# A change to a kernel

A Trainium2 kernel in raw Bass. Each change is traced through the code before it is run; then its result is given, and at the end why.

## The inputs

From the reference program:

~~~python
D_MODEL = 2048
BATCH = 1
SEQ = 256
DEPTH = 1
CHUNK = 64
EPS = 1e-6
MIX_WIDTH = D_MODEL
SSD_HEAD_DIM = 64
SSD_INNER = MIX_WIDTH // 2
SSD_HEADS = SSD_INNER // SSD_HEAD_DIM
SSD_GROUPS = 2
SSD_STATE = 128
SSD_CONV = 4
SSD_CONV_DIM = SSD_INNER + 2 * SSD_GROUPS * SSD_STATE
FOX_HEAD_DIM = 64
FOX_INNER = MIX_WIDTH - SSD_INNER
FOX_HEADS = FOX_INNER // FOX_HEAD_DIM
Q_BLOCK = 128
PEER_HEADS = 8
PEER_N_KEYS = 128
PEER_N_EXPERTS = PEER_N_KEYS * PEER_N_KEYS
PEER_KEY_DIM = 256
PEER_TOPK = 16
PEER_TOKEN_BLOCK = 128
IN_SPLITS = (SSD_INNER, SSD_CONV_DIM, SSD_HEADS, FOX_INNER, FOX_INNER, FOX_INNER, FOX_HEADS)
IN_PROJ_DIM = sum(IN_SPLITS)
N_MEM = 256
HEAD_DIM = 128
N_ATTN_HEADS = 8
ATTN_WIDTH = N_ATTN_HEADS * HEAD_DIM
CONV_CH = D_MODEL // 2
MIX_WIDTH_2 = ATTN_WIDTH + CONV_CH
IN_WIDTH = 3 * ATTN_WIDTH + 2 * CONV_CH
CONV_K = 31
MOBA_BLOCK = 256
MOBA_TOPK = 3
Q_CHUNK = 64
N_BUCKETS = 32
MAX_DISTANCE = 2048
N_CROSS_HEADS = 4
CROSS_HEAD_DIM = 128
def setup_inputs(seed=0):
    out = dict(first_inputs(seed))
    for name, value in second_inputs(seed + 1).items():
        if name != "x":
            out[name + "_2"] = value
    return out
def setup_inputs(seed=0):
    import zlib
    import numpy as np
    out = dict(_drawn_inputs(seed))
    spreads = {}
    factors = {'g_mix_2': 5.426,
     'conv_b_2': 3.152,
     'conv_ln_g_2': 5.822,
     'conv_ln_b_2': 6.466,
     'g_cross_2': 8.0,
     'g_mem_2': 8.0,
     'g_mlp_2': 9.465,
     'g_final_2': 7.911}
    for name, (base, spread) in spreads.items():
        noise = np.random.default_rng([zlib.crc32(name.encode()), seed]).standard_normal(out[name].shape)
        drawn = base * np.exp(spread * noise) if base else spread * noise
        out[name] = __import__('jax').numpy.asarray(drawn.astype(out[name].dtype))
    for name, factor in factors.items():
        out[name] = (out[name] * factor).astype(out[name].dtype)
    return out
~~~

## The kernel

This version passes the check below. Parts that the changes do not touch are left out, as marked.

~~~python
import numpy as np
import concourse.bass as bass
from concourse import mybir
from concourse.alu_op_type import AluOpType as ALU
from contextlib import ExitStack
F32 = mybir.dt.float32
F32R = mybir.dt.float32r
U32 = mybir.dt.uint32
ACT = mybir.ActivationFunctionType
AX = mybir.AxisListType
P = 128
D = 2048
T = 256
TT = T // P
KT = D // P
UNIT = 2048
EPS = 1e-6
RAW = 4
SPLIT = 2
NEG = -3.0e38
SSD_INNER, SSD_HEADS, SSD_CONV, XBC_TILES, Z_TILES = 1024, 16, 4, 12, 8
FOX_HEADS = 16
PEER_HEADS, PEER_KEYS, TOPK = 8, 128, 16
PICKS = PEER_HEADS * TOPK
TBLOCK, TBLOCKS = 32, T // 32
ATTN_HEADS, CONV_TILES, CONV_K, CROSS_HEADS = 8, 8, 31, 4
BUCKETS, REL = 32, 2 * T - 1
FF_ROUNDS = 4
PEER_ROUNDS = 8
STREAM = [("xbc", "F", 12), ("v1", "R", 8), ("z", "F", 8), ("qk1", "F", 16), ("out1", "R", 16), ("wq", "F", 16)]
for _r in range(PEER_ROUNDS):
    STREAM += [(f"u{_r}", "F", 16), (f"e{_r}", "R", 16)]
STREAM += [("in2", "F", 32), ("v2", "R", 8), ("out2", "R", 16),
# ... lines 34 to 39 stand in the diff
    UNIT0[_name], ROUND0[_name] = _u, _g
    _u += _n
    _g += {"F": _n // 4, "R": _n // 8, "C": 1, "O": 2}[_kind]
UNITS = _u
COLS = {}
_c = 0
for _name, _n in [("ln1", KT), ("gmix", KT), ("gcross", KT), ("gmem", KT), ("gmlp", KT),
                  ("cw1", XBC_TILES * SSD_CONV), ("cb1", XBC_TILES), ("nw1", Z_TILES), ("dskip", Z_TILES),
                  ("cw2", CONV_K * CONV_TILES), ("cb2", CONV_TILES), ("lg2", CONV_TILES), ("lb2", CONV_TILES)]:
    COLS[_name] = (_c, _c + _n)
    _c += _n
NCOLS = _c
CONSTS = {}
_c = 0
for _name, _n in [("ident", P), ("tri", P), ("ones", P), ("ntri", P), ("gt", P), ("flip", P),
                  ("mask", 2 * P), ("iota", P)]:
    CONSTS[_name] = (_c, _c + _n)
    _c += _n
NCONST = _c
class Steps:
    def __init__(self, eng, sem):
        self.eng, self.sem, self.n, self.loops = eng, sem, 0, []
    def did(self, inst):
        inst.then_inc(self.sem, 1)
        self.n += 1
    def wait(self):
# ... lines 66 to 83 left out
def build(nc, x_in, mem_in, stream, cols_in, consts_in, rows_in, wide_in, wdtf_in, keys_in,
          rel_in, onehot_in, out):
    ctx = ExitStack()
    with ctx:
# ... lines 88 to 90 left out
        def sb(name, shape, dt=F32):
            size = int(np.prod(shape[1:])) * 4
# ... lines 93 to 105 left out
        a2 = [sb("a2_hi", [P, KT, T], F32R), sb("a2_lo", [P, KT, T], F32R)]
# ... lines 107 to 127 left out
        v1 = at("v1", [P, TT, 1024], F32, work_at + 36864)
# ... lines 129 to 177 left out
        bank = [psum(f"bank{i}") for i in range(8)]
# ... lines 179 to 181 left out
        mm_done = sem("mm_done")
        bank_free = sem("bank_free")
# ... lines 184 to 222 left out
        at_tc = sem("at_tc")
        at_o = sem("at_o")
        at_oc = sem("at_oc")
        resid = sem("resid")
        s_wide = sem("s_wide")
# ... lines 228 to 258 left out
        cv_copied = sem("cv_copied")
        in1_copied = sem("in1_copied")
        in2_copied = sem("in2_copied")
        wq_copied = sem("wq_copied")
        mix_free = sem("mix_free")
        s_out = sem("s_out")
        fin = sem("fin")
        gates_d = nc.dram_tensor("gates_scratch", (TBLOCKS, P, PEER_KEYS * TBLOCK), F32, kind="Internal").ap()
        rel_d = nc.dram_tensor("rel_scratch", (ATTN_HEADS, 512), F32, kind="Internal").ap()
        NORMS = ["ln1", "ln2", "lnf", "gmix", "gmem", "gcross", "gmlp", "final"]
        NQ = {n: i for i, n in enumerate(NORMS)}
        BUILDS = ["ln1", "ln2"] + [f"u{r}" for r in range(1, PEER_ROUNDS)] + ["gmix", "gmem", "gcross", "gmlp"]
        BUILDS += [f"up{r}" for r in range(FF_ROUNDS)]
        BQ = {n: 16 * i for i, n in enumerate(BUILDS)}
        TRQ = {n: 16 * i for i, n in enumerate(n for n in BUILDS if n[0] != "u")}
        RU, RB, RT = 32, 24, 16
        HEAD0 = {"fox": 0, "moba": FOX_HEADS, "cross": FOX_HEADS + ATTN_HEADS}
        CAUSAL = dict(segs=[(0, P), (P, 2 * P)], turns=[(0, 0), (P, P), (2 * P, 2 * P)],
                      pv=[(0, 0, 2 * P, 0), (1, 2 * P, P, P)], width=3 * P)
        FULL = dict(segs=[(0, 2 * P), (2 * P, 2 * P)], turns=[(0, 0), (2 * P, P), (P, 2 * P), (3 * P, 3 * P)],
                    pv=[(0, 0, 2 * P, 0), (1, 2 * P, 2 * P, 0)], width=4 * P)
        FOX = dict(CAUSAL, name="fox", heads=FOX_HEADS, d=64, masked=True, p=fox_p, slots=4, t=fox_t,
                   s_banks=[4], o_banks=[7, 5], heads_out=2, kt=Z_TILES)
        MOBA = dict(CAUSAL, name="moba", heads=ATTN_HEADS, d=P, masked=True, p=moba_p, slots=3, t=moba_t,
                    s_banks=[4, 5], o_banks=[7], heads_out=1, kt=0)
# ... lines 284 to 290 stand in the diff
        block = ctx.enter_context(nc.Block())
        @block.sync
        def _(sp_eng):
            eng = nc.sync
            for tt in range(TT):
                eng.dma_start(x[:, tt, :], x_in[tt * P:(tt + 1) * P, :]).then_inc(s_x, 16)
            for j in range(RAW):
                eng.dma_start(raw[:, j, :], stream[j, :, :]).then_inc(raw_full[j], 16)
            with eng.Fori(1, UNITS // RAW) as g:
                for j in range(RAW):
                    eng.wait_ge(split_done, g * RAW + (j - RAW + 1))
                    eng.dma_start(raw[:, j, :], stream[bass.ds(g * RAW + j, 1), :, :].rearrange("a p n -> p (a n)"))\
                        .then_inc(raw_full[j], 16)
            for tt in range(TT):
                eng.wait_ge(fin, tt + 1)
                eng.dma_start(out[tt * P:(tt + 1) * P, :], x[:, tt, :]).then_inc(s_out, 16)
            eng.wait_ge(s_out, 32)
        @block.gpsimd
        def _(pool):
            eng = nc.gpsimd
            own = Steps(eng, pool_own)
            eng.dma_start(consts[:, :], consts_in).then_inc(s_small, 16)
            eng.dma_start(cols[:, :], cols_in).then_inc(s_small, 16)
            eng.dma_start(rows[:, :], rows_in.partition_broadcast(P)).then_inc(s_small, 16)
            eng.dma_start(wdtf[:, :, :], wdtf_in).then_inc(s_small, 16)
            own.do(eng.memset(stat[:, 12:14], -0.5))
            def rsqrt(name):
                eng.wait_ge(sq_done, TT * (NQ[name] + 1))
# ... lines 319 to 325 stand in the diff
            eng.dma_start(keys[:, :, :], keys_in).then_inc(s_keys, 16)
            def load_gates(r, g):
                src = gates_d[:, :, bass.ds(lin(0, (r, 16 * TBLOCK), (g, 4 * TBLOCK)), 4 * TBLOCK)]
                eng.dma_start(gbuf[:, bass.ds(g, 1), :, :].rearrange("p a b n -> p (a b) n"),
                              src.rearrange("b p n -> p b n")).then_inc(g_full, 16)
            for i in range(2):
                eng.wait_ge(g_write[i], 16 * (TBLOCKS // 2 + 1))
            with eng.Fori(0, 4) as g:
                load_gates(None, g)
                eng.wait_ge(g_full, lin(16, (g, 16)))
            with eng.Fori(1, PEER_ROUNDS) as r:
                with eng.Fori(0, 4) as g:
                    eng.wait_ge(g_used, lin(4 - 16, (r, 16), (g, 4)))
                    load_gates(r, g)
                    eng.wait_ge(g_full, lin(16, (r, 64), (g, 16)))
            eng.wait_ge(g_used, 16 * PEER_ROUNDS)
            eng.dma_start(wide[:, :], wide_in[1:2, :].partition_broadcast(P)).then_inc(s_wide, 16)
            rsqrt("lnf")
            rsqrt("gmix")
            eng.wait_ge(mm_done, UNIT0["in2"] + 1)
            eng.memset(padded[:, :, 0:CONV_K - 1], 0.0).then_inc(pad_zero, 1)
            eng.wait_ge(mm_done, UNIT0["out2"])
            eng.dma_start(rel_sb[:, :], rel_in).then_inc(s_rel, 16)
            eng.dma_start(oneh_sb[:, :], onehot_in).then_inc(s_rel, 16)
            eng.wait_ge(relT_done, 1)
# ... lines 351 to 354 left out
            eng.wait_ge(mm_done, UNIT0["out2"] + 1)
# ... lines 356 to 359 left out
            eng.wait_ge(mm_done, UNIT0["up0"] + 1)
# ... lines 361 to 363 left out
        def _(act):
# ... lines 365 to 369 left out
            def ahead(u, *loops):
                k = u + 2
                eng.wait_ge(mm_done, lin(u + 1, *loops))
                hi(lin(16 * (k // RAW + 1), *((v, n * 16 // RAW) for v, n in loops)), k)
            def feature(name, n, first, evict, r=None):
                u0 = UNIT0[name] + first
                with eng.Fori(0, n // 4) as g:
                    for j in range(4):
                        eng.wait_ge(mm_done, lin(u0 + j + 1, (r, RU), (g, 4)))
                        evict(g, j)
                        ahead(u0 + j, (r, RU), (g, 4))
            def row_units(name, pairs, evict=None, last=False, r=None, skip=0):
                u0 = UNIT0[name] + 8 * skip
                loops = pairs - 1 if last else pairs
                with eng.Fori(0, loops) as g:
                    for j in range(8):
                        ahead(u0 + j, (r, RU), (g, 8))
                        if evict and j % 4 == 3:
                            evict(g, j // 4)
                if last:
                    for j in range(6):
                        ahead(u0 + 8 * loops + j)
# ... lines 392 to 415 left out
            def head_copy(a, i):
                h = HEAD0[a["name"]] + i
                eng.wait_ge(at_t, h + 1)
                if h >= 2:
                    eng.wait_ge(at_o, h - 1)
                eng.activation(a["t"][:, i % 2, 0:a["width"]], bank[6][:, 0:a["width"]], ACT.Copy).then_inc(at_tc, 1)
            def attention(a):
                for i in range(a["heads"] + 1):
                    if i < a["heads"]:
                        head_exp(a, i)
                    if i >= 1:
                        head_copy(a, i - 1)
            junk_act = at("junk_act", [P, D], F32, work_at + 36864)
            eng.wait_ge(s_x, 32)
            squares("ln1", x)
            eng.sem_inc(bank_free, 4)
            for j in range(SPLIT):
                hi(16, j)
            eng.wait_ge(s_small, 64)
            scaled_tiles("ln1", "ln1")
            eng.wait_ge(sp_dve, 1)
            eng.activation(sp[:, 1, :, :], sp[:, 2, :, :], ACT.Exp).then_inc(sp_act, 1)
            eng.activation(rows[:, 32:48], rows[:, 32:48], ACT.Exp).then_inc(sp_act, 1)
            eng.wait_ge(sp_dve, 2)
            eng.activation(sp[:, 3, :, :], sp[:, 2, :, :], ACT.Ln).then_inc(sp_act, 1)
            feature("xbc", 12, 0, lambda g, j: eng.activation(
                inT[:, bass.ds(g * 4 + j, 1), :].rearrange("p a t -> p (a t)"), bank[j][:, 0:T], ACT.Copy)
                .then_inc(bank_free, 1))
            def mix_unit(s):
                u = UNIT0["v1"] + s
                eng.wait_ge(mm_done, u + 1)
                if s < 8:
                    if s % 4 == 3:
                        for tt in range(TT):
                            eng.activation(v1[:, tt, (s // 4) * 512:(s // 4) * 512 + 512], bank[2 * (s // 4) + tt][:, :],
                                           ACT.Copy).then_inc(bank_free, 1)
                elif s < 16:
                    eng.activation(inT[:, 4 + s, :], bank[s % 4][:, 0:T], ACT.Silu).then_inc(bank_free, 1)
                elif s < 32:
# ... lines 455 to 463 stand in the diff
                        eng.wait_ge(conv_done, n + 1)
                        eng.activation(inT[:, i, :], tmp[:, n % 4, :], ACT.Silu, bias=col("cb1", i)).then_inc(xbc_done, 1)
                n = s - SSD_AT - 1
                if 0 <= n < SSD_HEADS // 2:
# ... lines 468 to 488 stand in the diff
            squares("ln2", x)
            scaled_tiles("ln2", None)
            def copy_q(g, j):
                eng.activation(qT[:, bass.ds(g * 4 + j, 1), :].rearrange("p a t -> p (a t)"),
                               bank[j][:, 0:T], ACT.Copy).then_inc(bank_free, 1)
            feature("wq", 16, 0, copy_q)
            for tt in range(TT):
                for g in range(4):
                    eng.wait_ge(sk_done, 4 * tt + g + 1)
                    eng.activation(s_sb[tt][:, 4 * g:4 * g + 4, :], bank[4 + g][:, :].rearrange("p (a n) -> p a n", a=4),
                                   ACT.Copy).then_inc(sk_copied, 1)
            def gelu0(g, j):
                eng.activation(act0[:, bass.ds(g * 4 + j, 1), :].rearrange("p a t -> p (a t)"),
                               bank[j][:, 0:T], ACT.Gelu).then_inc(bank_free, 1)
            feature("u0", 16, 0, gelu0)
            for tt in range(TT):
                eng.wait_ge(sm_dve, tt + 1)
                eng.activation(sc[:, tt, :, :], sc[:, tt, :, :], ACT.Exp).then_inc(sm_act, 1)
            for i in range(2):
                eng.sem_inc(g_write[i], 16)
            eng.sem_inc(g_evict, 2)
            with eng.Fori(0, TBLOCKS // 2) as pair:
                for half in range(2):
                    eng.wait_ge(g_write[half], lin(16, (pair, 16)))
                    with eng.Fori(0, TBLOCK // 8) as b:
# ... lines 514 to 522 left out
            def gelu(r):
                def evict(g, j):
# ... lines 525 to 527 left out
                    eng.sem_inc(bank_free, 1)
# ... lines 529 to 537 left out
            def copy2(first, scale=1.0, func=ACT.Copy):
                def evict(g, j):
                    eng.activation(inT2[:, bass.ds(g * 4 + (first + j), 1), :].rearrange("p a t -> p (a t)"),
                                   bank[j][:, 0:T], func, scale=scale).then_inc(bank_free, 1)
# ... lines 542 to 546 left out
            def copy_v(g, c):
                for tt in range(TT):
                    eng.activation(v2[:, tt, bass.ds(lin(c * 512, (g, 1024)), 512)], bank[2 * c + tt][:, :],
                                   ACT.Copy).then_inc(bank_free, 1)
# ... lines 551 to 569 left out
            def copy_small(dst, scale=1.0):
                def evict(g, j):
                    eng.activation(dst[:, bass.ds(g * 4 + j, 1), :].rearrange("p a t -> p (a t)"),
                                   bank[j][:, 0:T], ACT.Copy, scale=scale).then_inc(bank_free, 1)
                return evict
            feature("ck", 4, 0, copy_small(ckT))
            for j in range(4):
                ahead(UNIT0["cv"] + j)
            for tt in range(TT):
                eng.activation(cv[:, tt, :], bank[tt][:, :], ACT.Copy).then_inc(bank_free, 2)
# ... lines 580 to 583 left out
            for j in range(4):
                ahead(UNIT0["co"] + j)
# ... lines 586 to 588 left out
            def relu(r, n0):
                def evict(g, j):
# ... lines 591 to 593 left out
                    eng.sem_inc(bank_free, 1)
# ... lines 595 to 603 left out
        def _(dve):
# ... lines 605 to 610 left out
            def ahead(u, *loops):
                lo(lin(u + 3, *loops), u + 2)
# ... lines 613 to 622 left out
            def feature(name, n, first=0, extra=None, steps=0, r=None):
                u0 = UNIT0[name] + first
                with eng.Fori(0, n // 4) as g:
                    own.enter(g, steps)
                    for j in range(4):
                        if extra:
                            extra(g, j)
                        ahead(u0 + j, (r, RU), (g, 4))
                    own.leave(n // 4)
            def add_chunk(c, pair, done):
                eng.wait_ge(mm_done, done)
                for tt in range(TT):
                    xs = x[:, tt, bass.ds(c, 512)]
                    eng.tensor_tensor(xs, bank[2 * pair + tt][:, :], xs, ALU.add).then_inc(bank_free, 1)
            def row_units(name, pairs, add=True, last=False, r=None, skip=0):
                u0 = UNIT0[name] + 8 * skip
                loops = pairs - 1 if last else pairs
                with eng.Fori(0, loops) as g:
                    for j in range(8):
                        ahead(u0 + j, (r, RU), (g, 8))
                        if add and j % 4 == 3:
                            add_chunk(lin((j // 4) * 512 + 1024 * skip, (g, 1024)), j // 4, lin(u0 + j + 1, (r, RU), (g, 8)))
                if last:
                    for j in range(8):
                        if j < 6:
                            ahead(u0 + 8 * loops + j)
                        if j % 4 == 3:
                            add_chunk(loops * 1024 + (j // 4) * 512, j // 4, u0 + 8 * loops + j + 1)
# ... lines 651 to 686 left out
            def out_split(a, k):
                eng.wait_ge(at_o, HEAD0[a["name"]] + (k + 1) * a["heads_out"])
                split(a2, a["kt"] + k, bank[a["o_banks"][k % len(a["o_banks"])]][:, 0:T], at_oc)
            def attention(a):
                for i in range(a["heads"] + 2):
# ... lines 692 to 695 left out
                    if i >= 2:
                        out_split(a, i - 2)
# ... lines 698 to 728 left out
            feature("xbc", 12)
# ... lines 730 to 756 left out
                eng.memset(stat[:, 11:12], 0.0).then_inc(cbm_done, 1)
            def values_dt(n):
                half, tt = n // 2, n % 2
                eng.wait_ge(xs_done, n + 1)
                eng.tensor_tensor(xdt[:, tt, half * 512:half * 512 + 512].rearrange("p (h c) -> p h c", c=64),
                                  bank[6 + n % 2][:, :].rearrange("p (h c) -> p h c", c=64),
                                  sp[:, 0, tt, half * 8:half * 8 + 8].unsqueeze(2).to_broadcast([P, 8, 64]),
                                  ALU.mult).then_inc(xdt_done, 1)
            def segments(h):
                b, c = bank[4 + (h // 2) % 2], (h % 2) * T
                eng.wait_ge(arow_done, h // 2 + 1)
                if h >= 2:
                    eng.wait_ge(m_done, h - 1)
                for k, (dst, src, bias) in enumerate([(0, 0, 0), (P, P, 2), (T, P, 1)]):
                    eng.tensor_scalar(seg[:, h % 2, dst:dst + P], b[:, c + src:c + src + P], acum[:, bias, h:h + 1], 0.0,
                                      ALU.add, ALU.min).then_inc(seg_raw, 1)
                eng.wait_ge(seg_raw, 3 * (h + 1))
                eng.sem_inc(seg_done, 1)
            def decay(h):
                eng.wait_ge(exp_done, h + 1)
                if h >= 6:
                    eng.wait_ge(y_done, h - 5)
                eng.tensor_tensor(seg_m[:, h % 6, :], seg[:, h % 2, :], cbm[:, h // 8, :], ALU.mult).then_inc(m_done, 1)
            def gated_y(i):
                eng.wait_ge(y_done, 2 * i + 2)
# ... lines 782 to 790 stand in the diff
                if s < 6:
                    convolve(2 * s)
                    convolve(2 * s + 1)
                if s == 4:
                    masked_cb()
                if s in (6, 7):
                    values_dt(2 * (s - 6))
                    values_dt(2 * (s - 6) + 1)
                n = s - SSD_AT
                if 1 <= n <= SSD_HEADS // 2:
                    decay(2 * n - 2)
                    decay(2 * n - 1)
                if 0 <= n < SSD_HEADS // 2:
# ... lines 804 to 822 stand in the diff
                i = s - FOX_AT
                if 0 <= i < FOX_HEADS:
# ... lines 825 to 836 stand in the diff
            from_tmp("ln2", a1)
            feature("wq", 16)
            waiting = [UNIT0["u0"] + j for j in range(16)]
            def fill(n=1):
                for _ in range(n):
                    if waiting:
                        ahead(waiting.pop(0))
            def best(n, src, v, i):
                for k in range(2):
                    ks = slice(8 * k, 8 * k + 8)
                    for h in range(n):
                        own.did(eng.max(v[:, h, ks], src[:, h, :]))
                    own.wait()
                    fill()
                    for h in range(n):
                        own.did(eng.max_index(i[:, h, ks], v[:, h, ks], src[:, h, :]))
                    own.wait()
                    if k == 0:
                        for h in range(n):
                            own.did(eng.match_replace(src[:, h, :], v[:, h, ks], src[:, h, :], NEG))
                        own.wait()
                        fill()
            for tt in range(TT):
                eng.wait_ge(sk_copied, 4 * (tt + 1))
                best(16, s_sb[tt], top_v, top_i)
# ... lines 862 to 910 left out
            with eng.Fori(0, 4) as g:
                own.enter(g, 4)
                for j in range(4):
# ... lines 914 to 918 left out
                    split(a2, None, tile0, a2_ready, ap=bass.ds(lin(j, (g, 4)), 1))
                own.leave(4)
            row_units("e0", 2)
            with eng.Fori(0, PEER_ROUNDS - 1) as r:
                own.enter(r, 16)
                def gated(g, j):
# ... lines 925 to 929 left out
                    split(a2, None, tmp[:, j, :], tmp_split, ap=bass.ds(lin(j, (g, 4)), 1))
# ... lines 931 to 941 left out
            eng.wait_ge(bank_free, 4 * ROUND0["out2"] + 4)
# ... lines 943 to 970 left out
            for i in range(CONV_TILES):
                eng.wait_ge(cn_done2, i + 1)
                split(a2, ATTN_HEADS + i, conv[:, i, :], a2_ready)
# ... lines 974 to 979 left out
            for j in range(4):
                ahead(UNIT0["cv"] + j)
# ... lines 982 to 985 left out
            for j in range(4):
                ahead(UNIT0["co"] + j)
                add_chunk(j * 512, j % 2, UNIT0["co"] + j + 1)
# ... lines 989 to 991 left out
            def square(r, n0):
                def extra(g, j):
                    eng.wait_ge(tmp_full, lin(n0 + j + 1, (r, RT), (g, 4)))
                    own.do(eng.tensor_tensor(tmp[:, j, :], tmp[:, j, :], tmp[:, j, :], ALU.mult))
                    split(a2, None, tmp[:, j, :], tmp_split, ap=bass.ds(lin(j, (g, 4)), 1))
# ... lines 997 to 1007 left out
        def _(pe):
            eng = nc.tensor
            mm = nc.tensor.matmul
            def feature_unit(j, act_t, built=None):
# ... lines 1012 to 1020 left out
                last.then_inc(mm_done, 1)
            def feature(name, n, act_t, r=None, built=None):
                u0, b0 = UNIT0[name], 4 * ROUND0[name]
                with eng.Fori(0, n // 4) as g:
                    for j in range(4):
                        eng.wait_ge(split_done, lin(u0 + j + 1, (r, RU), (g, 4)))
                        eng.wait_ge(bank_free, lin(b0 + j + 1, (r, RB), (g, 4)))
                        feature_unit(j, act_t, built if j == 0 else None)
            def row_unit(j, banks, act_t, k0, first, end):
                hi, lo = w_hi[j % SPLIT], w_lo[j % SPLIT]
                for k in range(4):
                    ns = slice(k * 512, k * 512 + 512)
                    for tt in range(TT):
                        o = banks[tt][:, :]
                        ts = slice(tt * P, tt * P + P)
                        mm(o, act_t[0][:, k0 + k, ts], hi[:, ns], start=first and k == 0, stop=False)
                        mm(o, act_t[0][:, k0 + k, ts], lo[:, ns], start=False, stop=False)
                        last = mm(o, act_t[1][:, k0 + k, ts], hi[:, ns], start=False, stop=end and k == 3)
                last.then_inc(mm_done, 1)
            def row_units(name, pairs, act_t, r=None, ready=None, skip=0):
                u0, b0 = UNIT0[name] + 8 * skip, 4 * ROUND0[name] + 4 * skip
                with eng.Fori(0, pairs) as g:
                    for j in range(8):
                        c = j // 4
                        eng.wait_ge(split_done, lin(u0 + j + 1, (r, RU), (g, 8)))
                        if j % 4 == 0:
                            eng.wait_ge(bank_free, lin(b0 + 2 * c + 2, (r, RB), (g, 4)))
                        if ready and c == 0:
                            ready(j)
                        row_unit(j, bank[2 * c:2 * c + 2], act_t, 4 * (j % 4), j % 4 == 0, j % 4 == 3)
# ... lines 1051 to 1071 left out
            def head_turn(a, i):
                h = HEAD0[a["name"]] + i
                eng.wait_ge(at_p, 2 * (h + 1))
                if h >= 1:
                    eng.wait_ge(at_tc, h)
                for src, dst in a["turns"]:
                    last = eng.transpose(bank[6][:, dst:dst + P], a["p"][:, i % a["slots"], src:src + P], C("ident"))
                last.then_inc(at_t, 1)
            def head_out(a, i, values):
                h, d = HEAD0[a["name"]] + i, a["d"]
                k, n = i // a["heads_out"], len(a["o_banks"])
                eng.wait_ge(at_tc, h + 1)
                if i % a["heads_out"] == 0 and k >= n:
                    eng.wait_ge(at_oc, OUT0[a["name"]] + k - n + 1)
                p0 = d * (i % a["heads_out"])
                o = bank[a["o_banks"][k % n]]
                for m, (kb, src, w, dst) in enumerate(a["pv"]):
                    last = mm(o[p0:p0 + d, dst:dst + w], values(i, kb), a["t"][:, i % 2, src:src + w],
                              start=m == 0, stop=m == len(a["pv"]) - 1)
                last.then_inc(at_o, 1)
            def attention(a, scores, values):
                for i in range(a["heads"] + 2):
                    if i < a["heads"]:
                        head_scores(a, i, scores)
                    if 1 <= i <= a["heads"]:
                        head_turn(a, i - 1)
                    if i >= 2:
                        head_out(a, i - 2, values)
# ... lines 1100 to 1109 left out
            feature("xbc", 12, a1)
# ... lines 1111 to 1152 left out
            def mean_square(i):
                if i == 0:
                    eng.wait_ge(seg_done, SSD_HEADS)
                if i == 4:
                    eng.wait_ge(rv_done, 1)
                eng.wait_ge(ysq_done, i + 1)
                mm(bank[5][:, 0:T], C("ones"), tmp[:, i % 4, :], start=i % 4 == 0, stop=i % 4 == 3).then_inc(ms_done, 1)
            def fox_scores(i, b):
                t, p0 = i // 2, 64 * (i % 2)
                q, k = inT[p0:p0 + 64, 20 + 2 * t, :], inT[p0:p0 + 64, 21 + 2 * t, :]
                f = [sp[:, 1, tt, 16 + i:17 + i] for tt in range(TT)]
                mm(b[:, 0:P], q[:, 0:P], k[:, 0:P], start=True, stop=False)
                mm(b[:, 0:P], C("tri"), f[0].to_broadcast([P, P]), start=False, stop=False)
                mm(b[:, 0:P], f[0].to_broadcast([P, P]), C("ntri"), start=False, stop=True)
                mm(b[:, P:3 * P], q[:, P:T], k, start=True, stop=False)
                mm(b[:, P:2 * P], f[0].to_broadcast([P, P]), C("gt"), start=False, stop=False, skip_group_check=True)
                mm(b[:, 2 * P:3 * P], f[1].to_broadcast([P, P]), C("ntri"), start=False, stop=False, skip_group_check=True)
                return mm(b[:, P:3 * P], C("tri"), f[1].to_broadcast([P, T]), start=False, stop=True)
            def mix_side(s):
                if s == 0:
                    cumulative()
                if s == 4:
                    c_b()
                if s == 6:
                    values_turn(0)
                    values_turn(1)
                if s == 7:
                    values_turn(2)
                    values_turn(3)
                n = s - SSD_AT
                if 0 <= n < SSD_HEADS // 2:
                    arow(n)
# ... lines 1185 to 1210 stand in the diff
                    eng.wait_ge(split_done, UNIT0["v1"] + s + 1)
                    if s % 4 == 0:
                        eng.wait_ge(bank_free, 4 * ROUND0["v1"] + 2 * c + 2)
                    row_unit(s, bank[2 * c:2 * c + 2], a1, 4 * (s % 4), s % 4 == 0, s % 4 == 3)
                elif s < 32:
                    eng.wait_ge(split_done, UNIT0["v1"] + s + 1)
                    eng.wait_ge(bank_free, 4 * ROUND0["z"] + (s - 8) + 1)
# ... lines 1218 to 1228 stand in the diff
            turn("ln2", h2)
            feature("wq", 16, a1, built="ln2")
            eng.wait_ge(s_keys, 16)
            eng.wait_ge(bank_free, 4 * ROUND0["u0"] + 4)
            for tt in range(TT):
                for g in range(4):
                    if tt:
                        eng.wait_ge(sk_copied, 4 * (tt - 1) + g + 1)
                    for i in range(4):
                        last = mm(bank[4 + g][:, i * P:i * P + P], qT[:, 4 * g + i, tt * P:tt * P + P], keys[:, 4 * g + i, :],
                                  start=True, stop=True)
                    last.then_inc(sk_done, 1)
            feature("u0", 16, a1)
            eng.wait_ge(picks_done, TT)
            for n in range(3):
                for tt in range(TT):
                    o = bank[6 + n // 2][:, (n % 2) * T + tt * P:(n % 2) * T + tt * P + P]
                    last = eng.transpose(o, picked[:, tt, n, :], C("ident"))
            last.then_inc(pickT_psum, 1)
            eng.sem_inc(g_mm, 8)
            with eng.Fori(0, T // 8) as b:
                for j in range(8):
                    k = j // 4
                    eng.wait_ge(oh_done, lin(2 * j + 2, (b, 16)))
                    if j % 4 == 0:
                        eng.wait_ge(g_evict, lin(k + 1, (b, 2)))
                    mm(bank[4 + k][:, (j % 4) * P:(j % 4) * P + P], pick_b[:, j, :], pick_a[:, j, :], start=True, stop=True)\
                        .then_inc(g_mm, 1)
            row_units("e0", 2, a2, ready=lambda j: eng.wait_ge(a2_ready, Z_TILES + 4 * j + 4))
            with eng.Fori(0, PEER_ROUNDS - 1) as r:
                feature("u1", 16, a1, r)
                row_units("e1", 2, a2, r, hidden("u1", r))
# ... lines 1261 to 1282 left out
            eng.wait_ge(a2_ready, Z_TILES + 16 + CONV_TILES)
            attention(MOBA, moba_scores, lambda i, kb: v2[:, kb, i * P:i * P + P])
            eng.wait_ge(at_oc, FOX_HEADS // 2 + ATTN_HEADS)
            row_units("out2", 2, a2)
# ... lines 1287 to 1289 left out
            u0, r0 = UNIT0["cv"], ROUND0["cv"]
            eng.wait_ge(bank_free, 4 * r0 + 2)
            for j in range(4):
                eng.wait_ge(split_done, u0 + j + 1)
                row_unit(j, bank[0:2], a1, 4 * j, j == 0, j == 3)
# ... lines 1295 to 1300 left out
            eng.wait_ge(bank_free, 4 * ROUND0["co"] + 4)
            attention(CROSS, cross_scores, lambda i, kb: cv[:, kb, i * P:i * P + P])
            eng.wait_ge(at_oc, FOX_HEADS // 2 + ATTN_HEADS + CROSS_HEADS)
            u0, r0 = UNIT0["co"], ROUND0["co"]
            for j in range(4):
                eng.wait_ge(split_done, u0 + j + 1)
                eng.wait_ge(bank_free, 4 * r0 + 2 * j + 2)
                row_unit(j, bank[2 * (j % 2):2 * (j % 2) + 2], a2, 0, True, True)
            eng.wait_ge(normed, 12)
            turn("gmlp", norm)
            with eng.Fori(0, FF_ROUNDS) as r:
                feature("up0", 16, a1, r, "gmlp")
                row_units("down0", 2, a2, r, hidden("up0", r))
def _feature_units(w):
    k, n = w.shape
    return w.reshape(KT, P, n // P, P).transpose(2, 1, 0, 3).reshape(n // P, P, UNIT)
def _row_units(w):
    k, n = w.shape
    return w.reshape(k // 512, 4, P, n // 512, 512).transpose(3, 0, 2, 1, 4).reshape(-1, P, UNIT)
def _cols(v):
    return v.reshape(-1, P).T
def _bucket(dist):
    dist = np.asarray(dist)
    exact = BUCKETS // 2
    nf = np.maximum(dist, exact).astype(np.float32)
    large = exact + (np.log(nf / np.float32(exact)) / np.float32(np.log(2048 / exact)) * np.float32(BUCKETS - exact)).astype(np.int32)
    return np.where(dist < exact, dist, np.minimum(large, BUCKETS - 1))
def _constants():
    p, c = np.arange(P)[:, None], np.arange(P)[None, :]
    tri = (p <= c).astype(np.float32)
    causal = np.where(p >= c, 0.0, NEG).astype(np.float32)
    consts = np.concatenate([
        np.eye(P, dtype=np.float32), tri, np.ones((P, P), np.float32), -tri, 1 - tri,
        (p + c == P - 1).astype(np.float32), np.zeros((P, P), np.float32), causal,
        np.broadcast_to(np.arange(P, dtype=np.float32), (P, P))], axis=1)
    onehot = np.zeros((BUCKETS, REL), np.float32)
    j = np.arange(REL)
    onehot[_bucket(np.maximum(T - 1 - j, 0)), j] = 1.0
    return np.ascontiguousarray(consts), onehot
def kernel(**inputs):
    import concourse.bacc as bacc
    from concourse.bass_utils import run_bass_kernel_spmd as run
    a = {k: np.asarray(v) for k, v in inputs.items()}
    w_in = a["w_in"]
    z, xbc, dt, q, k, v, f = np.split(w_in, np.cumsum([1024, 1536, 16, 1024, 1024, 1024]), axis=1)
    w2 = a["w_in_2"][0]
# ... lines 1347 to 1353 stand in the diff
    units += [_feature_units(m) for m in (val2, gate2, q2, k2)] + [_row_units(v2), _row_units(a["w_out_2"][0])]
    units += [_feature_units(a["wk_c_2"][0]), _row_units(a["wv_c_2"][0]), _feature_units(a["wq_c_2"][0]), _row_units(a["wo_c_2"][0])]
    for r in range(FF_ROUNDS):
        units += [_feature_units(up[:, r * D:(r + 1) * D]), _row_units(down[r * D:(r + 1) * D])]
    stream = np.concatenate(units, axis=0)
    assert stream.shape[0] == UNITS
    cols = np.concatenate([
        _cols(a["ln1_w"]), _cols(a["g_mix_2"][0]), _cols(a["g_cross_2"][0]), _cols(a["g_mem_2"][0]), _cols(a["g_mlp_2"][0]),
        a["conv_w"].reshape(SSD_CONV, XBC_TILES, P).transpose(2, 1, 0).reshape(P, -1), _cols(a["conv_b"]),
        _cols(a["ssd_norm_w"]), _cols(np.repeat(a["d_skip"], 64)),
        a["conv_w_2"][0].reshape(CONV_K, CONV_TILES, P).transpose(2, 0, 1).reshape(P, -1), _cols(a["conv_b_2"][0]),
        _cols(a["conv_ln_g_2"][0]), _cols(a["conv_ln_b_2"][0])], axis=1)
    consts, onehot = _constants()
    keys = np.stack([a["peer_k1"], a["peer_k2"]], axis=1).reshape(16, PEER_KEYS, P).transpose(2, 0, 1)
    arrays = {
        "x": a["x"].reshape(T, D), "mem": a["mem_2"].reshape(T, D), "stream": stream, "cols": cols, "consts": consts,
        "rows": np.concatenate([a["dt_bias"], a["fox_f_bias"], a["a_log"]])[None, :],
        "wide": np.stack([a["ln2_w"], a["lnf_w"], a["g_final_2"]]),
        "wdtf": np.concatenate([dt, f], axis=1).reshape(KT, P, 32).transpose(1, 0, 2),
        "keys": keys, "rel": a["rel_bias_2"], "onehot": onehot,
    }
    arrays = {f"{n}_dram": np.ascontiguousarray(v) for n, v in arrays.items()}
    nc = bacc.Bacc("TRN2", target_bir_lowering=False, num_devices=1)
    aps = [nc.dram_tensor(n, v.shape, mybir.dt.from_np(v.dtype), kind="ExternalInput").ap() for n, v in arrays.items()]
    aps.append(nc.dram_tensor("out_dram", (T, D), F32, kind="ExternalOutput").ap())
# ... lines 1379 to 1381 left out
~~~

## The check

Each version is built for the chip and then run in the instruction-level simulator with its race detector on. The run must end, and the outputs must be finite and agree with the reference within bounds. A version can fail by a data race, a semaphore race, a deadlock, NaN or inf, wrong values, a read of memory that it has not written, or a refusal by the build. The simulator fills memory that was never written with NaN and refuses most reads of bytes that still belong to an earlier tile.

## Change 1, to the kernel above

~~~diff
--- before.py
+++ after.py
@@ -34,6 +34,7 @@
           ("ck", "F", 4), ("cv", "C", 4), ("cq", "F", 4), ("co", "O", 4)]
 for _r in range(FF_ROUNDS):
     STREAM += [(f"up{_r}", "F", 16), (f"down{_r}", "R", 16)]
+OUT1_ORDER = [(0, 0), (0, 1), (0, 2), (1, 0), (1, 1), (1, 2), (0, 3), (1, 3)]
 UNIT0, ROUND0 = {}, {}
 _u = _g = 0
 for _name, _kind, _n in STREAM:
@@ -284,7 +285,7 @@
         CROSS = dict(FULL, name="cross", heads=CROSS_HEADS, d=P, masked=False, p=cross_p, slots=2, t=cross_t,
                      s_banks=[4, 5], o_banks=[7], heads_out=1, kt=0)
         OUT0 = {"fox": 0, "moba": FOX_HEADS // 2, "cross": FOX_HEADS // 2 + ATTN_HEADS}
-        MIX_STEPS, MIX_TAIL = 35, 5
+        MIX_STEPS = 38
         MIX_ORDER = [8, 9, 10, 11, 0, 1, 2, 3, 4, 5, 6, 7]
         SSD_AT = 8
         FOX_AT = 19
@@ -319,7 +320,7 @@
                 own.do(eng.tensor_scalar(stat[:, 4:6], stat[:, 0:2], 1.0 / D, EPS, ALU.mult, ALU.add))
                 eng.tensor_tensor(stat[:, 2:4], stat[:, 4:6], stat[:, 12:14], ALU.pow).then_inc(rs_done, 1)
             rsqrt("ln1")
-            eng.wait_ge(mm_done, UNIT0["out1"] + 4)
+            eng.wait_ge(mm_done, UNIT0["out1"] + 8)
             eng.dma_start(wide[:, :], wide_in[0:1, :].partition_broadcast(P)).then_inc(s_wide, 16)
             rsqrt("ln2")
             eng.wait_ge(mm_done, UNIT0["wq"])
@@ -455,9 +456,7 @@
                     eng.activation(inT[:, 4 + s, :], bank[s % 4][:, 0:T], ACT.Copy, scale=64 ** -0.5 if s % 2 == 0 else 1.0)\
                         .then_inc(bank_free, 1)
                 ahead(u)
-            for s in range(MIX_STEPS + MIX_TAIL):
-                if s < MIX_STEPS:
-                    mix_unit(s)
+            for s in range(MIX_STEPS):
                 if 1 <= s <= 6:
                     for n in (2 * s - 2, 2 * s - 1):
                         i = MIX_ORDER[n]
@@ -468,21 +467,22 @@
                     for h in (2 * n, 2 * n + 1):
                         eng.wait_ge(seg_done, h + 1)
                         eng.activation(seg[:, h % 2, :], seg[:, h % 2, :], ACT.Exp).then_inc(exp_done, 1)
-                i = s - 15
+                i = s - 14
                 if 0 <= i < Z_TILES:
                     eng.wait_ge(y_out, i + 1)
                     if i >= 4:
                         eng.wait_ge(ms_done, i - 3)
                     eng.activation(tmp[:, i % 4, :], inT[:, i, :], ACT.Square).then_inc(ysq_done, 1)
-                if s == 25:
+                if s == 24:
                     for g in range(2):
                         eng.wait_ge(rv_done, g + 1)
                         eng.activation(rms[:, g, :], rms[:, g, :], ACT.Sqrt).then_inc(rt_done, 1)
                 if 0 <= s - FOX_AT - 1 < FOX_HEADS:
                     head_exp(FOX, s - FOX_AT - 1)
-                if 0 <= s - FOX_AT - 3 < FOX_HEADS:
-                    head_copy(FOX, s - FOX_AT - 3)
-            for j in range(3, 8):
+                if 0 <= s - FOX_AT - 2 < FOX_HEADS:
+                    head_copy(FOX, s - FOX_AT - 2)
+                mix_unit(s)
+            for j in range(6, 8):
                 ahead(UNIT0["out1"] + j)
             row_units("out1", 1, skip=1)
             eng.wait_ge(resid, 2)
@@ -782,9 +782,7 @@
                 own.do(eng.scalar_tensor_tensor(inT[:, i, :], inT[:, i, :], col("dskip", i), bank[6 + i % 2][:, 0:T],
                                                 ALU.mult, ALU.add))
                 eng.tensor_tensor(inT[:, i, :], inT[:, i, :], inT[:, XBC_TILES + i, :], ALU.mult).then_inc(y_out, 1)
-            for s in range(MIX_STEPS + MIX_TAIL):
-                if s < MIX_STEPS:
-                    ahead(UNIT0["v1"] + s)
+            for s in range(MIX_STEPS):
                 if s == 0:
                     cumulative()
                     eng.wait_ge(bank_free, 4 * ROUND0["v1"] + 4)
@@ -804,19 +802,17 @@
                     segments(2 * n)
                     segments(2 * n + 1)
                 if 0 <= n - 3 < Z_TILES:
-                    if n == 3:
-                        eng.wait_ge(bank_free, 4 * ROUND0["z"] + 8)
                     eng.wait_ge(bank_free, 4 * ROUND0["z"] + 4 + n - 3 + 1)
                     gated_y(n - 3)
-                if s in (20, 24):
-                    g = (s - 20) // 4
+                if s in (19, 23):
+                    g = (s - 19) // 4
                     eng.wait_ge(ms_done, 4 * (g + 1))
                     eng.tensor_scalar(rms[:, g, :], bank[5][:, 0:T], 1.0 / 512, EPS, ALU.mult, ALU.add).then_inc(rv_done, 1)
-                if s == 26:
+                if s == 25:
                     eng.wait_ge(rt_done, 2)
                     own.do(eng.reciprocal(rms[:, :, :], rms[:, :, :]))
-                if 26 <= s < 30:
-                    for i in (2 * (s - 26), 2 * (s - 26) + 1):
+                if 25 <= s < 29:
+                    for i in (2 * (s - 25), 2 * (s - 25) + 1):
                         own.do(eng.scalar_tensor_tensor(inT[:, i, :], inT[:, i, :], col("nw1", i), rms[:, i // 4, :],
                                                         ALU.mult, ALU.mult))
                         split(a2, i, inT[:, i, :], a2_ready)
@@ -825,12 +821,12 @@
                     head_max(FOX, i)
                 if 0 <= i - 1 < FOX_HEADS:
                     head_norm(FOX, i - 1)
-                if i >= 6 and i % 2 == 0 and (i - 6) // 2 < FOX_HEADS // 2:
-                    out_split(FOX, (i - 6) // 2)
-            for j in range(3, 8):
+                if i >= 4 and i % 2 == 0:
+                    out_split(FOX, (i - 4) // 2)
+                ahead(UNIT0["v1"] + s)
+            for j in range(6, 8):
                 ahead(UNIT0["out1"] + j)
-                if j % 4 == 3:
-                    add_chunk((j // 4) * 512, j // 4, UNIT0["out1"] + j + 1)
+                add_chunk((j - 6) * 512, j - 6, UNIT0["out1"] + j + 1)
             row_units("out1", 1, skip=1)
             resid_ready()
             normalise("ln2", x, h2, 1)
@@ -1185,26 +1181,25 @@
                 if 0 <= n - 3 < SSD_HEADS // 2:
                     ssd_head(2 * (n - 3))
                     ssd_head(2 * (n - 3) + 1)
-                if 0 <= s - 17 < Z_TILES:
-                    mean_square(s - 17)
+                if 0 <= s - 16 < Z_TILES:
+                    mean_square(s - 16)
                 i = s - FOX_AT
                 if 0 <= i < FOX_HEADS:
                     eng.wait_ge(bank_free, 4 * ROUND0["qk1"] + 4 + 2 * (i // 2) + 2)
                     head_scores(FOX, i, fox_scores)
+                if 0 <= i - 2 < FOX_HEADS:
+                    head_turn(FOX, i - 2)
                 if 0 <= i - 3 < FOX_HEADS:
-                    head_turn(FOX, i - 3)
-                if 0 <= i - 5 < FOX_HEADS:
-                    head_out(FOX, i - 5, lambda i, kb: v1[:, kb, i * 64:i * 64 + 64])
+                    head_out(FOX, i - 3, lambda i, kb: v1[:, kb, i * 64:i * 64 + 64])
             def out1_unit(j):
-                c = j // 4
+                c, k = OUT1_ORDER[j]
                 eng.wait_ge(split_done, UNIT0["out1"] + j + 1)
-                if j % 4 == 0:
+                if k == 0:
                     eng.wait_ge(bank_free, 4 * ROUND0["out1"] + 2 * c + 2)
-                if j == 0:
                     eng.wait_ge(a2_ready, Z_TILES)
-                if j in (2, 3):
-                    eng.wait_ge(at_oc, 4 * (j - 1))
-                row_unit(j, bank[2 * c:2 * c + 2], a2, 4 * (j % 4), j % 4 == 0, j % 4 == 3)
+                if k >= 2:
+                    eng.wait_ge(at_oc, 4 * (k - 1))
+                row_unit(j, bank[2 * c:2 * c + 2], a2, 4 * k, k == 0, k == 3)
             def mix_unit(s):
                 if s < 8:
                     c = s // 4
@@ -1218,11 +1213,10 @@
                     feature_unit(s, a1)
                 else:
                     out1_unit(s - 32)
-            for s in range(MIX_STEPS + MIX_TAIL):
+            for s in range(MIX_STEPS):
                 mix_side(s)
-                if s < MIX_STEPS:
-                    mix_unit(s)
-            for j in range(3, 8):
+                mix_unit(s)
+            for j in range(6, 8):
                 out1_unit(j)
             row_units("out1", 1, a2, skip=1)
             eng.wait_ge(normed, 4)
@@ -1347,7 +1341,9 @@
     q2, k2, v2, val2, gate2 = np.split(w2, [1024, 2048, 3072, 4096], axis=1)
     up, down = a["w1_2"][0], a["w2_2"][0]
     qk = np.stack([_feature_units(q), _feature_units(k)], axis=1).reshape(-1, P, UNIT)
-    units = [_feature_units(xbc), _row_units(v), _feature_units(z), qk, _row_units(a["w_out"]), _feature_units(a["peer_wq"])]
+    out1 = _row_units(a["w_out"])
+    out1 = np.concatenate([out1[[4 * c + k for c, k in OUT1_ORDER]], out1[8:]])
+    units = [_feature_units(xbc), _row_units(v), _feature_units(z), qk, out1, _feature_units(a["peer_wq"])]
     for r in range(PEER_ROUNDS):
         es = slice(r * D, (r + 1) * D)
         units += [_feature_units(a["peer_u"][es].T), _row_units(a["peer_v"][es])]
~~~

### Trace

1. The diff, hunk by hunk.
- `OUT1_ORDER`: new order of (chunk, k) for the first eight out1 units.
- `MIX_STEPS = 38`, `MIX_TAIL` gone: 38 steps, out1 units 0..5 inside the loop.
- Pool: the `wide` load waits for `mm_done` at `UNIT0["out1"] + 8`.
- ACT: side work now precedes `mix_unit(s)`; squares move to s-14, Sqrt to 24, `head_copy` to lag 2; the tail covers j=6,7.
- DVE: `ahead` moves to the step's end; one `bank_free` wait is removed; rms steps are 19/23, 25, 25..28; `out_split` starts at i=4; the tail is j=6,7.
- PE: `mean_square` moves to s-16, turn to lag 2, out to lag 3; `out1_unit` follows the order.
- Host: the first eight out1 units are permuted.

2. Base numbers. UNIT0: v1 12, z 20, qk1 28, out1 44, wq 60. ROUND0: v1 3, z 4, qk1 6, out1 10. Step s is unit 12+s. `bank_free` starts at 4 and reaches 16 after xbc, 20 after v1, 28 after z and 44 after qk1.

3. Host order against PE. `_row_units` gives index 4·chunk+k, and `out1[[4 * c + k ...]]` yields 0,1,2,4,5,6,3,7, then 8..15. PE runs unit j with `c, k = OUT1_ORDER[j]` and reads a2 tiles from `4 * k`, so weights and activations agree. The weight slot `w_hi[j % SPLIT]` follows stream position, which is still j. The name is module level, so both uses resolve.

4. Out1 accumulation. Chunk 0 opens at j=0 on banks 0,1; chunk 1 opens at j=3 on banks 2,3, while chunk 0 is still open. The PSUM page of the Trainium skill says a first matmul clears bits in its own bank and quadrants only, so the second group does not disturb the first. j=0 waits for `bank_free` 42, j=3 for 44, all qk1 evictions. Each k=0 unit waits for `a2_ready` 8. k=2 waits for `at_oc` 4 (tiles 8..11), k=3 for 8. Chunk 0 ends at j=6 and chunk 1 at j=7. DVE calls `add_chunk(0, 0, 51)` and `add_chunk(512, 1, 52)`, which match. The `skip=1` units then wait for 46 and 48, and the two adds and the next one supply 46, 48 and onward.

5. Does late `ahead` deadlock the weight pipeline? PE unit s needs `split_done` 12+s+1, made by ACT and DVE in step s-2. Therefore PE side(s+2) can be reached only after steps s-1 are complete, and DVE or ACT side work in step s may wait for PE side work up to step s+2. DVE's `ahead` at step s needs the hi part, which ACT makes after `mm_done` for unit s. Each dependency must be checked against this.

6. First steps. DVE s=0 waits for `bank_free` 16 before `ahead`; ACT supplies it in the xbc loop, whose aheads already covered units 12 and 13. The hidden `cumulative` on PE could formerly not depend on DVE's step 0, since DVE first waited there on unit 0 through the hi part; the new position of `ahead` only relaxes that. ACT step s (1..6) needs `conv_done` 2s, from DVE step s-1. v1 eviction at s=3 and 7 gives 18 and 20; z's first unit needs 17.

7. SSD steps. With n=s-8: DVE segments(2n) wait for arow(n), PE side s. ACT exponentiates them at step s+1, and DVE decays them at step s+1. The ACT side of s+1 needs only `seg_done` from DVE step s, so there is no cycle. `ssd_head` of pair m is at PE 11+m, after DVE 9+m. decay(2n-1) needs head 2n-7, PE step s-1. At n=3 the wait removed was `bank_free` 24. Does gated_y(0) lose an ordering? It reads inT[12], evicted as count 21, and the remaining `wait_ge(... 4 + n - 3 + 1)` is exactly 21. The Silu writes of inT[0..7] precede that increment on ACT's FIFO queue. Closed.

8. RMS steps. Square(i): ACT 14+i, after gated_y(i) at DVE 11+i. mean_square(i): PE 16+i, after it. For i=0 `seg_done` 16 comes from DVE step 15. tmp reuse at i=4 waits for `ms_done` 1, PE 16 against ACT 18. DVE s=19 waits for `ms_done` 4, issued in PE side 19; PE i=4 at step 20 waits for `rv_done` 1. DVE 23 waits for 8, PE side 23. ACT 24 takes both, DVE 25 takes `rt_done` 2, and tiles 0..7 are split at 25..28, before out1 at 32.

9. FOX pipeline for head i: scores PE 19+i, max DVE 19+i, exp ACT 20+i, norm DVE 20+i, turn PE 21+i, copy ACT 21+i, out PE 22+i, and `out_split(k)` DVE 23+2k. Turn needs `at_p` from DVE one step earlier; copy needs the turn of the same step; out needs the copy one step earlier; `out_split(k)` needs head 2k+1, PE side 23+2k. All lie within step 5's bound. Scores(15) at PE 34 needs `bank_free` 44, from ACT step 31. Last trips: turn 15 at 36, out 15 at 37, `out_split(7)` at 37 with (18-4)/2=7. 38 steps cover everything. j=6 waits for `at_oc` 8, from that same DVE step; its split was made at step 36.

10. Bank 5, shared by the mean squares and odd fox outputs. `head_out(2)` is at PE 24 and k=1 has no `at_oc` wait. DVE reads bank 5 for g=1 at its step 23. Is that read ordered before the write? `at_tc` 3 leads back through `at_p` 6 only to DVE step 22, so that chain is insufficient. But PE step 24 first runs `head_scores(5)` into bank 4, the only fox score bank (`s_banks=[4]`), which cannot be reused until head 4 has been consumed. Its consumer chain includes `head_max(4)` at DVE 23, placed after the rms `tensor_scalar` in the same step. VectorE is FIFO, so the read is finished. The wait inside `head_scores` is left out, yet any safe reuse of bank 4 must hang on head 4's maximum.

11. Other banks. Bank 6: head_turn(0) follows `at_p` 2 from DVE 20, later than gated_y(6) at 17. Bank 7: head_out(0) at PE 22 likewise follows gated_y(7), DVE 18. Reuse with k>=2 waits for `at_oc` k-1. The two heads of a pair use partitions 0-63 and 64-127, hence separate quadrants. The t slots are held by `at_o` h-1.

12. `wide` load. If it overlays v1 or fox buffers, the last PE read is head_out(15) at side 37, before j=6. `mm_done` 52 comes after j=7, and j=6 waited for all eight `out_split`s, so both PE and DVE uses are over. The old threshold of 48 would have been early; the new one follows the move. The address of `wide` is left out, but the bound covers these users.

13. Tails. ACT and DVE call `ahead` for j=6,7, splitting units 52 and 53; inside the loop s=37 split unit 51. None is missed or repeated. DVE's j=7 `ahead` needs `mm_done` 52, which PE supplies without awaiting DVE's adds.

14. Weighing. No fault was found. The riskiest new access is head_out(2) into bank 5 at PE step 24, closed by the bank 4 reuse in `head_scores(5)` and the DVE order of step 23; its wait is unseen, which leaves some doubt. The forecast is a pass.

Verdict before the run: it passes the check (chance of passing: 85 in 100).

### Result

The version passed the check.

## Why change 1 passed

A near version failed with a data race:

~~~text
RaceCondition: Single-core race (core 0)
WRITE(fox_t_77) without proper synchronization with prior op WRITE(wide_85) that updates s_wide to 16, but this WRITE only waited on s_wide >= 0. The prior op is SDMA packets on SWDGE queue 0 (qPoolDynamic) engines 0,1,2,3,4,5,6,7,8,9,10,11,12,13,14,15 (#4 on engine 0).
Prior Instruction I-192 :  PL DMACopy wait:S[mm_done]>=48 out=[dt.float32@wide_85_set:[[2048, 128], [1, 2048]]] in=[dt.float32@wide_dram_set:[[0, 128], [1, 2048]]] queue=qPoolDynamic mode=Copy oob_is_err=True cce_op=AluOpType.bypass single_packet=False ant_dge_precooked=False  update:S[s_wide]+=16
[cut]
~~~

From that version to this one:

~~~diff
--- before.py
+++ after.py
@@ -321,5 +321,5 @@
                 eng.tensor_tensor(stat[:, 2:4], stat[:, 4:6], stat[:, 12:14], ALU.pow).then_inc(rs_done, 1)
             rsqrt("ln1")
-            eng.wait_ge(mm_done, UNIT0["out1"] + 4)
+            eng.wait_ge(mm_done, UNIT0["out1"] + 8)
             eng.dma_start(wide[:, :], wide_in[0:1, :].partition_broadcast(P)).then_inc(s_wide, 16)
             rsqrt("ln2")
~~~

The weakest place is the Pool load into `wide`, whose bytes by the message conflict with `fox_t`. Before the change, `mm_done` 48 meant that unit j=3 was done, and that unit had waited for `at_oc` 4·(3-1)=8: every fox output had been split, so every `head_copy` was over.

`OUT1_ORDER` makes j=3 the pair (1, 0), which waits for `bank_free` 44 and `a2_ready` 8 but not for `at_oc`. It is issued at PE step 35, while `head_turn` of head 15 comes at step 36. ACT therefore writes `fox_t` for head 15 after count 48 can be met, and its write for head 14 is not ordered before that count either.

The near version kept `UNIT0["out1"] + 4`. Its message shows `wait:S[mm_done]>=48` on the DMA into `wide_85` and an unordered write to `fox_t_77`. The message does not name the head; likely it is 14 or 15.

With `+ 8` the count is 52. Units j=6 and j=7 both have k=3 and pass `eng.wait_ge(at_oc, 4 * (k - 1))`, so eight splits are done. Each split follows `at_o`, which follows `at_tc`, so all ACT copies, PE reads and DVE splits precede the load. The deciding rule comes from the code's semaphore chain; the overlap comes from the message.

On a chip. No chip run of this version is shown, and a pass in the simulator leaves that open.

The trace in hindsight. The forecast was right. Step 12 decided it: it called the old threshold of 48 early and derived safety at 52 from `at_oc` 8. It listed only PE and DVE uses, while the message names a write to `fox_t`, which `head_copy` makes on ACT; the same `at_oc` chain covers that. 

Step 14 ranked bank 5 above this load. Step 10 rested on the left-out wait inside `head_scores`, and step 12 on the left-out address of `wide`. The pass settles the bank 5 doubt for the checker only; the near message confirms that `wide` meets a fox buffer. The trace named no second fault.

To carry over. When units counted by one semaphore are reordered, recheck each threshold on that semaphore in other queues: find which unit now stands at that count and whether it still carries the wait, here `at_oc` 8, that made reuse of the buffer safe.
